# A change to a kernel

A Trainium2 kernel in Tile. Each change is traced through the code before it is run; then its result is given, and at the end why.

## The inputs

From the reference program:

~~~python
D_MODEL = 1024
BATCH = 1
SEQ = 128
DEPTH = 2
DEC_BATCH = 1
DEC_SEQ = 1024
PAST_LEN = 128
GRID_W = 64
HEAD_DIM = 64
A_HEADS = 8
A_KV_HEADS = 2
A_GROUP = A_HEADS // A_KV_HEADS
B_HEADS = 4
WINDOW = 128
BLOCK = 128
N_BAND = -(-WINDOW // BLOCK)
ROPE_BASE = 10000.0
ATT_SIZES = [A_HEADS * HEAD_DIM, A_KV_HEADS * HEAD_DIM, A_KV_HEADS * HEAD_DIM,
             B_HEADS * 2 * HEAD_DIM, B_HEADS * 2 * HEAD_DIM, B_HEADS * 2 * HEAD_DIM]
ATT_IN = sum(ATT_SIZES)
ATT_OUT = A_HEADS * HEAD_DIM + B_HEADS * 2 * HEAD_DIM
D_RNN = 1280
RNN_BLOCKS = 10
RNN_BW = D_RNN // RNN_BLOCKS
CONV_W = 4
CONV_LEFT = (CONV_W - 1) // 2
RGLRU_C = 8.0
D_FF = 4 * D_MODEL
N_ATT = (DEPTH + 1) // 2
N_REC = DEPTH // 2
EPS = 1e-6
SCALE = HEAD_DIM ** -0.5
NEG = -1e30
kernel_name = 'hybrid_diffusion_prefix_step'
F32 = jnp.float32
~~~

The reference program's inputs, by name, type and shape:

~~~text
x_prompt: float32 [1, 128, 1024]
x_sample: float32 [1, 1024, 1024]
cache_a_k: float32 [1, 1, 128, 2, 64]
cache_a_v: float32 [1, 1, 128, 2, 64]
cache_b_k: float32 [1, 1, 128, 4, 128]
cache_b_v: float32 [1, 1, 128, 4, 128]
state_fwd: float32 [1, 1, 1280]
state_bwd: float32 [1, 1, 1280]
c: float32 [1, 1024]
c_ctx: float32 [1024]
norm1: float32 [2, 1024]
norm2: float32 [2, 1024]
w_ada: float32 [2, 1024, 6144]
b_ada: float32 [2, 6144]
w_mlp1: float32 [2, 1024, 4096]
w_mlp2: float32 [2, 4096, 1024]
att_w_in: float32 [1, 1024, 2304]
att_w_out: float32 [1, 1024, 1024]
att_sink: float32 [1, 8]
att_lam_qk: float32 [1, 4, 64]
att_subln: float32 [1, 128]
rec_w_in: float32 [1, 1024, 2560]
rec_conv_w: float32 [1, 4, 1280]
rec_conv_b: float32 [1, 1280]
rec_w_a: float32 [1, 2, 10, 128, 128]
rec_b_a: float32 [1, 2, 1280]
rec_w_x: float32 [1, 2, 10, 128, 128]
rec_b_x: float32 [1, 2, 1280]
rec_lam: float32 [1, 2, 1280]
rec_w_out: float32 [1, 1280, 1024]
final_norm: float32 [1024]
~~~

## The kernel

This version passes the check below. Parts that the changes do not touch are left out, as marked.

~~~python
from contextlib import ExitStack
import concourse.bass as bass
import concourse.tile as tile
from concourse import bass_isa, mybir
from concourse._compat import with_exitstack
F32 = mybir.dt.float32
F16 = mybir.dt.float16
BF16 = mybir.dt.bfloat16
I32 = mybir.dt.int32
AF = mybir.ActivationFunctionType
ALU = mybir.AluOpType
AX = mybir.AxisListType.X
PSUM = bass.MemoryType.PSUM
DRAM = bass.MemoryType.DRAM
P = 128
D = 1024
# ... lines 17 to 19 left out
NT = LAT + CTX
CH = ((0, 512), (512, 1024), (1024, 1152))
STREAM = (0, 0, 1)
BLKS = ((0, 1, 2, 3), (4, 5, 6, 7), (8,))
SEG = ((0, LAT), (LAT, NT))
NRB = 10
DRNN = NRB * P
DFF = 4096
EPS = 1e-6
SCALE = 64 ** -0.5
LAM_INIT = 0.2
WCH = 2048
class Net:
    def __init__(self, ctx, tc, a, outs):
        self.tc, self.nc, self.a, self.o = tc, tc.nc, a, outs
        self.ctx = ctx
        pool = self.pool = lambda n, b, **k: ctx.enter_context(tc.tile_pool(name=n, bufs=b, **k))
        self.c = pool("const", 1)
        self.sm = pool("small", 6)
        self.hk = pool("hk", 1)
# ... lines 40 to 52 stand in the diff
        return self.acc.tile([P, 1536], F32, tag=f"acc{i}", name=f"acc{i}")
    def pow2(self, q, mx, top):
        v = self.nc.vector
        qi = q.bitcast(I32)
        v.tensor_scalar(q[:, 0:1], mx, 1e-12, None, op0=ALU.max)
        v.tensor_scalar(qi[:, 0:1], qi[:, 0:1], 0x7F800000, None, op0=ALU.bitwise_and)
        v.tensor_scalar(qi[:, 0:1], qi[:, 0:1], -1.0, float((253 + top) << 23), op0=ALU.mult, op1=ALU.add)
        v.tensor_scalar(qi[:, 1:2], qi[:, 0:1], -1.0, float(254 << 23), op0=ALU.mult, op1=ALU.add)
    def absmax(self, out, src, nfree=None):
# ... lines 62 to 79 stand in the diff
            nc.scalar.activation(hi, src, AF.Copy)
            (eng or nc.vector).tensor_tensor(lo, src, hi, op=ALU.subtract)
        else:
            nc.scalar.activation(hi, src, AF.Copy, scale=s)
            nc.vector.scalar_tensor_tensor(lo, src, s, hi, op0=ALU.mult, op1=ALU.subtract)
    def wset(self, pool, name, size, stg, pairs, **kw):
        self.stg, self.wp, self.wsize = pool("stg" + name, stg, **kw), pool("wp" + name, pairs, **kw), size
# ... lines 87 to 93 stand in the diff
        n = kt * m
        q = self.sm.tile([P, 3], F32, tag="wq", name="wq", bufs=8)
        self.absmax(q[:, 2:3], st[:, :n])
        self.pow2(q, q[:, 2:3], 15)
        hi = self.wp.tile([P, self.wsize], F16, tag="hi", name="hi")
        lo = self.wp.tile([P, self.wsize], F16, tag="lo", name="lo")
        self.split(hi[:, :n], lo[:, :n], st[:, :n], q[:, 0:1])
        r = lambda t: t[:, :n].rearrange("p (k m) -> p k m", k=kt)
        return r(hi), r(lo), q
    def chunk(self, w, c0):
        return Chunk(self, w[:, c0:c0 + P].rearrange("(k p) m -> p k m", p=P))
    def wcols(self, w, c0, n):
        return self.load_w(w[:, c0:c0 + n].rearrange("(k p) m -> p k m", p=P), KD, n)
    def mm(self, out, w, h, chunks, start, stop):
        nc = self.nc
        for p, (wi, hj) in enumerate(((0, 0), (0, 1), (1, 0))):
            for a, b in chunks:
                nc.tensor.matmul(out[:, a:b], w[wi], h[hj][:, a:b], start=start and p == 0, stop=stop and p == 2)
    def gemm(self, out, ws, hs, chunks=CH):
        n = len(ws)
        for k in range(n):
            self.mm(out, ws[k], hs[k], chunks, k == 0, k == n - 1)
    def setup(self):
        nc, a = self.nc, self.a
        ctx, tc = self.ctx, self.tc
        self.ident = self.ctile(P, "ident")
# ... lines 120 to 125 stand in the diff
            return r0 + n
        with tc.tile_pool(name="rows", bufs=1) as rp:
            def to_cols(name, aps):
                t = rp.tile([P, P], F32, tag=name, name=name)
                r = 0
                for ap in aps:
                    r = rows(t, r, ap)
                ps = self.bank()
                nc.tensor.transpose(ps[:, :r], t[:r, :], self.ident[:r, :r])
                o = self.ctile(r, name + "T")
                nc.vector.tensor_copy(o, ps[:, :r])
                return o
            tl = lambda ap: ap.rearrange("a (n p) -> (a n) p", p=P)
            p0 = to_cols("p0", [tl(a["c"]), tl(a["c_ctx"].rearrange("(a f) -> a f", a=1)), tl(a["norm1"]), tl(a["norm2"]),
                                tl(a["final_norm"].rearrange("(a f) -> a f", a=1)),
                                a["att_subln"], tl(a["state_fwd"][:, 0]), tl(a["state_bwd"][:, 0])])
            self.norm = {(1, 0): p0[:, 16:24], (1, 1): p0[:, 24:32], (2, 0): p0[:, 32:40], (2, 1): p0[:, 40:48]}
# ... lines 143 to 156 left out
            nc.vector.tensor_scalar(e, e, 1.0, None, op0=ALU.add)
            nc.vector.reciprocal(e, e)
            self.sc = self.ctile([P, KD, 32], "sc")
# ... lines 160 to 163 left out
        self.mod = [self.ctile([P, 48, 2], f"mod{l}") for l in range(2)]
        self.sp = self.small_prep()
    def small_prep(self):
        nc = self.nc
        v = nc.vector
        t = self.ctile([P, 4, 20], "spt")
        z, e, s, w = (t[:, i] for i in range(4))
        lam = self.rlam
        out = self.ctile([P, 2, 20], "sp")
        nc.scalar.activation(z, lam, AF.Abs)
        nc.scalar.activation(e, z, AF.Exp, scale=-1.0)
        v.tensor_scalar(s, e, 2.0, None, op0=ALU.add)
        v.reciprocal(s, s)
        v.tensor_tensor(s, s, e, op=ALU.mult)
        v.tensor_tensor(w, s, s, op=ALU.mult)
        acc = e
        v.memset(acc, 2.0 / 17.0)
        for n in (15, 13, 11, 9, 7, 5, 3, 1):
            v.tensor_tensor(acc, acc, w, op=ALU.mult)
            v.tensor_scalar(acc, acc, 2.0 / n, None, op0=ALU.add)
        v.tensor_tensor(acc, acc, s, op=ALU.mult)
        v.tensor_scalar(z, lam, -1.0, 0.0, op0=ALU.mult, op1=ALU.max)
        v.tensor_tensor(acc, acc, z, op=ALU.add)
# ... lines 187 to 193 stand in the diff
        per = n // 512
        ps = None
        for k in range(KD):
            st = []
# ... lines 198 to 210 stand in the diff
        src = tr.rearrange("p (s g z) -> p g s z", s=4, g=4)
        b = self.bada[l][:, 16 * third:16 * third + 16].rearrange("p (g s) -> p g s", s=4)
        for c in range(2):
            nc.vector.tensor_tensor(m[:, :, :, c], src[:, :, :, c], b, op=ALU.add)
        yield
    def norm_params(self, l, which):
        nc = self.nc
        v = nc.vector
        o = 0 if which == 1 else 24
        shift, scale = self.mod[l][:, o:o + 8, :], self.mod[l][:, o + 8:o + 16, :]
        key = f"n{l}{which}"
        AB = self.ctile([P, 2, KD, 2], "AB" + key)
        z = self.ctile(8, "z" + key)
        A, B = AB[:, 0], AB[:, 1]
        g = self.norm[which, l].unsqueeze(2).to_broadcast([P, KD, 2])
        v.scalar_tensor_tensor(A, scale, 1.0, g, op0=ALU.add, op1=ALU.mult)
# ... lines 227 to 231 left out
        v.tensor_tensor(z[:, 5:6], z[:, 3:4], t[:, 3:4], op=ALU.add)
        v.tensor_tensor(z[:, 2:3], z[:, 3:4], z[:, 4:5], op=ALU.add)
# ... lines 234 to 237 left out
    def rstd_cols(self, key):
        return self.ctile(9, "rstd" + key)
    def norm_chunk(self, X, c, rst, A, B, tp):
# ... lines 241 to 243 left out
        rb = self.bank()
        for i, blk in enumerate(BLKS[c]):
            nc.tensor.matmul(rb[:, i * P:(i + 1) * P], rst[:, blk:blk + 1].to_broadcast([P, P]), self.ident, start=True, stop=True)
        for k in range(KD):
# ... lines 248 to 252 left out
            nc.vector.scalar_tensor_tensor(lo[:, a:b], u[:, :n], B[:, k, s:s + 1], hi[:, a:b], op0=ALU.add, op1=ALU.subtract)
    def new_h(self, n=KD, pool=None):
        hs = []
        for k in range(n):
            p = self.hk if k < 8 else pool
            t = p.tile([P, 2, NT], F16, tag=f"hk{k}", name=f"hk{k}")
            hs.append((t[:, 0], t[:, 1]))
        return hs
    def finish_chunk(self, X, sq, rst, c, m, tp):
# ... lines 262 to 266 left out
        else:
# ... lines 268 to 270 left out
            eng.tensor_tensor(sq[:, a:b], sq[:, a:b], t[:, :n], op=ALU.add)
        if m == KD - 1:
            ps = self.bank()
# ... lines 274 to 277 left out
            nb = len(bl)
            nc.vector.tensor_scalar(v[:, :nb], ps[:, :nb], 1.0 / D, EPS, op0=ALU.mult, op1=ALU.add)
            self.rsqrt(rst[:, bl[0]:bl[0] + nb], v[:, :nb], nb)
    def residual(self, X, plan, xin, last, sq, rst, tp):
        nc = self.nc
        def evac(ps, m, gc, c):
            a, b = CH[c]
            s = STREAM[c]
            nc.vector.scalar_tensor_tensor(X[:, m, a:b], ps[:, a:b], gc[:, s:s + 1], xin(m)[:, a:b], op0=ALU.mult, op1=ALU.add)
        def evac_all(ps, m, gc):
            for s, (a, b) in enumerate(SEG):
                nc.vector.scalar_tensor_tensor(X[:, m, a:b], ps[:, a:b], gc[:, s:s + 1], xin(m)[:, a:b], op0=ALU.mult, op1=ALU.add)
        ntail = 2 if last else 0
        for ent in plan[:len(plan) - ntail]:
            m, ws, hs, gc = ent()
            ps = self.acct()
            self.gemm(ps, ws, hs)
            evac_all(ps, m, gc)
            if last:
                for c in range(3):
                    self.finish_chunk(X, sq, rst, c, m, tp)
        if last:
            tail = [e() for e in plan[-2:]]
            pss = [self.acct() for _ in tail]
            for c in range(3):
                for ps, (m, ws, hs, gc) in zip(pss, tail):
                    self.gemm(ps, ws, hs, chunks=CH[c:c + 1])
                    evac(ps, m, gc, c)
                    self.finish_chunk(X, sq, rst, c, m, tp)
    def mlp(self, l, X, np_, sq, rst, tp, hp):
# ... lines 308 to 310 left out
        A, B, z, gate = np_
        NG = DFF // 512
        def up(g):
            G = [None] * 4
            Ws = [self.wcols(w1, g * 512 + c * 256, 256) for c in range(2)]
            y = self.sm.tile([P, 10], F32, tag="mz", name="mz", bufs=4)
# ... lines 317 to 331 left out
            def wk(c, m):
                hi, lo, _ = Ws[c]
                return [(hi[:, k, m * P:(m + 1) * P], lo[:, k, m * P:(m + 1) * P]) for k in range(KD)]
            if g == 0:
                pss = [self.acct() for _ in range(2)]
                for ch in range(3):
                    for m in range(2):
                        self.gemm(pss[m], wk(0, m), self.h, chunks=CH[ch:ch + 1])
                for m in range(2):
                    evac(pss[m], m, y[:, 4:5])
            for c in range(1 if g == 0 else 0, 2):
                for m in range(2):
                    ps = self.acct()
# ... lines 345 to 347 left out
        def down(g, G, y):
            plan = []
            for c in range(2):
                hi, lo, q = self.load_w(w2[g * 512:(g + 1) * 512, c * 512:c * 512 + 512].rearrange("(k p) m -> p k m", p=P), 4, 512)
                gc = self.sm.tile([P, 4, 2], F32, tag="gc", name="gc", bufs=4)
                iv = self.small(1, "iv")
                v.tensor_tensor(iv, y[:, 6:7], q[:, 1:2], op=ALU.mult)
                v.tensor_scalar(gc, gate[:, 4 * c:4 * c + 4, :], iv, None, op0=ALU.mult)
                for m in range(4):
                    ws = [(hi[:, k, m * P:(m + 1) * P], lo[:, k, m * P:(m + 1) * P]) for k in range(4)]
                    plan.append(lambda t=(4 * c + m, ws, G, gc[:, m, :]): t)
            self.residual(X, plan, lambda m: X[:, m], g == NG - 1, sq, rst, tp)
        prev = None
        for g in range(NG + 1):
            cur = up(g) if g < NG else None
            if prev:
                down(g - 1, *prev)
            prev = cur
# ... lines 366 to 372 stand in the diff
        A, B, z, gate = np_
        w_in = a["att_w_in"][0]
        H2 = z[:, 2:3]
        invh = z[:, 1:2]
        KW = NT + CTX
        pool = lambda n, b: es.enter_context(tc.tile_pool(name=n, bufs=b))
        one = pool("a1", 1)
        two = pool("a2", 2)
        cs_t = one.tile([P, 2, LAT], F32, tag="rope", name="rope")
        nc.sync.dma_start(out=cs_t, in_=a["consts"][:, 3 * P:3 * P + 2 * LAT].rearrange("p (a t) -> p a t", a=2))
        cos, sin = cs_t[:, 0], cs_t[:, 1]
        tmp = lambda: two.tile([P, KW], F32, tag="t", name="t", bufs=1)
        mk = tmp()[:, :2 * P].rearrange("p (a t) -> p a t", a=2)
        nc.sync.dma_start(out=mk, in_=a["consts"][:, P:3 * P].rearrange("p (a t) -> p a t", a=2))
        mkb = one.tile([P, 3, P], BF16, tag="mkb", name="mkb")
        v.tensor_copy(mkb[:, 0:2], mk)
# ... lines 389 to 396 left out
        v.tensor_reduce(lz[:, 0:2], lp, axis=AX, op=ALU.add)
        nc.scalar.activation(lz[:, 0:2], lz[:, 0:2], AF.Exp)
        v.tensor_tensor(lz[:, 2:3], lz[:, 0:1], lz[:, 1:2], op=ALU.subtract)
        v.tensor_scalar(lz[:, 2:3], lz[:, 2:3], LAM_INIT, None, op0=ALU.add)
        nc.scalar.activation(lz[:, 3:4], lz[:, 2:3], AF.Abs)
        v.tensor_scalar(lz[:, 3:4], lz[:, 3:4], 1.0, None, op0=ALU.add)
# ... lines 403 to 408 left out
        def cached(n, c0, w):
            t = two.tile([P, P], F32, tag="ck", name="ck")
# ... lines 411 to 419 left out
        def bound(q, wq, mult, cache, top):
            v.tensor_scalar(q[:, 2:3], wq[:, 2:3], H2, 32.0 * mult, op0=ALU.mult, op1=ALU.mult)
            if cache is not None:
# ... lines 423 to 432 left out
        res = {}
        col = {"va": 640, "ka": 512, "qa": 0, "vb": 1792, "kb": 1280, "qb": 768}
        todo = [("ka", 0), ("va", 0), ("qa", 0), ("vb", 0), ("kb", 0), ("qb", 0)]
        for h in range(1, 4):
            todo += [("kb", h), ("qb", h), ("qa", h), ("vb", h)]
        chunks = [self.chunk(w_in, col[k] + P * h) for k, h in todo]
        prepared = {}
        def prep(i):
            ch = chunks[i]
            yield
            ch.peak()
            yield
            yield
            ch.bits()
            yield
            ch.high()
            yield
            ch.low()
            yield
        post = []
        def rope(t, lat, sl):
            t2 = two.tile([P, 512], F32, tag="t2", name="t2", bufs=1)
            l2 = lat[:, sl]
            v.stream_shuffle(t2, l2, mask=[(i + 16) % 32 for i in range(32)])
            nc.gpsimd.tensor_tensor(l2, l2, cos[:, sl], op=ALU.mult)
            nc.gpsimd.tensor_tensor(t2, t2, sin[:, sl], op=ALU.mult)
            nc.gpsimd.tensor_tensor(l2, l2, t2, op=ALU.add)
        def parts(n, t, key, q, out, cn, c0, pool_, tag, bufs, done):
            off = CTX if key else 0
            lat = t[:, off:off + LAT]
            if key:
                ckt = cached(cn, c0, P)
            yield
            rope(t, lat, slice(0, 512))
# ... lines 467 to 473 stand in the diff
                o = two.tile([P, P], F32, tag="ko", name="ko", bufs=1)
                nc.scalar.activation(o, ps[:, P:2 * P], AF.Copy, scale=q[:, 1:2])
                nc.sync.dma_start(out=out, in_=o)
            yield
            yield
            H = two.tile([P, 2, KW], F16, tag="HL", name="HL", bufs=1)
            nc.scalar.activation(H[:, 0, :n], t[:, :n], AF.Copy)
            nc.gpsimd.tensor_tensor(H[:, 1, :n], t[:, :n], H[:, 0, :n], op=ALU.subtract)
            yield
            yield
            r = []
            for x in range(2):
                rows = slice(64 * x, 64 * x + 64)
                T = pool_.tile([P, 2 if key else 1, n], F16, tag=f"{tag}{x}", name=f"{tag}{x}", bufs=bufs)
                for p in range(2):
                    nc.sync.dma_start(out=T[64 * p:64 * p + 64, :, :], in_=H[rows, :, :n] if key else H[rows, p:p + 1, :n])
                r.append(T)
            done(r)
        def tail(i, ps, q):
            kind, h = todo[i]
            if kind[0] == "v":
                V = (one if kind == "va" else two).tile([P, 2, 10, P], F16, tag=kind, name=kind)
# ... lines 496 to 498 left out
                t = two.tile([P, P], F32, tag="vo", name="vo", bufs=1)
# ... lines 500 to 502 left out
                res[kind, h] = V
                yield
# ... lines 505 to 512 left out
                    v.tensor_scalar(oq[:, 6:7], self.subln, oq[:, 3:4], 1.0 - LAM_INIT, op0=ALU.mult, op1=ALU.mult)
                else:
                    ivo = one.tile([P, 1], F32, tag=f"ivo{h}", name=f"ivo{h}")
                    v.tensor_tensor(ivo, inv_sw, q[:, 1:2], op=ALU.mult)
                    res["ivo", h] = ivo
            else:
                key = kind[0] == "k"
                off = CTX if key else 0
                t = tmp()
                nc.scalar.activation(t[:, off:off + NT], ps[:, :NT], AF.Copy, scale=q[:, 3:4])
                if not key:
                    s = one.tile([P, 1], F32, tag=f"cs{kind}{h}", name=f"cs{kind}{h}")
                    kq = res["q", "k" + kind[1], 0 if kind == "qa" else h]
                    v.tensor_scalar(s, q[:, 1:2], kq[:, 1:2], SCALE, op0=ALU.mult, op1=ALU.mult)
                    res["cs", kind, h] = s
                def done(r):
                    res[kind, h] = r
# ... lines 530 to 535 stand in the diff
            for _ in prep(0):
                pass
            rest = None
            for i, (kind, h) in enumerate(todo):
                W = chunks[i]
                nxt = prep(i + 1) if i + 1 < len(chunks) else iter(())
                q = one.tile([P, 4], F32, tag=f"q{kind}{h}", name=f"q{kind}{h}")
                res["q", kind, h] = q
                isv = kind[0] == "v"
# ... lines 545 to 553 stand in the diff
                                for p, (x, y) in enumerate(((0, 0), (1, 0), (0, 1))):
                                    nc.tensor.matmul(ps[:, blk * P:(blk + 1) * P], self.h[kk][x][:, blk * P:(blk + 1) * P], W.v[y][:, kk, :],
# ... lines 556 to 565 stand in the diff
                    for _ in rest:
                        pass
                rest = tail(i, ps, q)
                next(rest)
            for _ in rest:
                yield
        def otile():
            return two.tile([P, 2, 512], F16, tag="ot", name="ot", bufs=2)
        def stile():
            return two.tile([P, 2 * NT], F32, tag="S", name="S", bufs=3)
        def transposed(W, nb):
            WT = two.tile([P, 18, P], F16, tag="WT", name="WT")
            nc.sync.dma_start_transpose(out=WT[:, :nb, :], in_=W)
            return WT
        class UnitA:
            def __init__(u, j, n):
                u.j, u.n, u.g = j, n, j // 2
                if n == 8:
                    u.pieces, u.vbl, u.masks = [(0, 9 * P, P)], [9], []
                else:
                    b0, b1 = max(0, n - 1), min(7, n + 1)
                    u.pieces = [(0, 0, P), (P, P + b0 * P, (b1 - b0 + 1) * P)]
                    u.vbl = [0] + [1 + b for b in range(b0, b1 + 1)]
                    u.masks = ([(P, 0)] if n > 0 else []) + ([(P + (b1 - b0) * P, 1)] if n < 7 else [])
                u.nb = len(u.vbl)
# ... lines 591 to 597 stand in the diff
                for x in range(2):
                    q = Q[x][:, 0, n * P:(n + 1) * P]
                    o0 = 512 * x
                    for i, (d0, s0, w) in enumerate(u.pieces):
                        ms = u.masks if i == len(u.pieces) - 1 else []
                        for p in range(2):
# ... lines 604 to 609 stand in the diff
                v.tensor_scalar(st[:, 2:4], st[:, 0:2], -1.0, None, op0=ALU.mult)
                v.tensor_tensor(st[:, 4:6], sink[:, 2 * j:2 * j + 2], st[:, 0:2], op=ALU.subtract)
            def exps(u):
                st = u.st
# ... lines 614 to 624 stand in the diff
                flat = S.rearrange("p x n -> p (x n)")
                nc.scalar.activation(W[:, :2 * nk], flat, AF.Copy)
                nc.gpsimd.tensor_tensor(W[:, 2 * nk:], flat, W[:, :2 * nk], op=ALU.subtract)
# ... lines 628 to 639 stand in the diff
                ot = res["ota"]
                oc = P * (u.n % 4)
                self.split(ot[:, 0, oc:oc + P], ot[:, 1, oc:oc + P], po[:, :P], oq[:, 5:6])
                if u.n in (3, 7, 8):
                    a0, b0 = CH[gi]
                    nc.sync.dma_start(out=oD[u.j, :, :, a0:b0], in_=ot[:, :, :b0 - a0])
        class UnitB:
            def __init__(u, h, n):
                u.h, u.n = h, n
                u.k0, u.nk, u.vbl = (9 * P, P, [9]) if n == 8 else (0, NT, list(range(9)))
# ... lines 650 to 667 stand in the diff
                st = u.st
                v.reciprocal(st[:, 6:8], st[:, 4:6])
                v.tensor_tensor(st[:, 6:8], st[:, 6:8], lw, op=ALU.mult)
                nc.gpsimd.tensor_scalar(u.S[:, 1], u.S[:, 1], st[:, 7:8], 1.0, op0=ALU.mult, op1=ALU.mult)
            def weights(u):
                S, nk = u.S, u.nk
                v.scalar_tensor_tensor(S[:, 0], S[:, 0], u.st[:, 6:7], S[:, 1], op0=ALU.mult, op1=ALU.add)
                W = two.tile([P, 2 * NT], F16, tag="W", name="W")[:, :2 * nk]
                nc.scalar.activation(W[:, :nk], S[:, 0], AF.Copy)
                nc.gpsimd.tensor_tensor(W[:, nk:], S[:, 0], W[:, :nk], op=ALU.subtract)
# ... lines 678 to 687 stand in the diff
                Ot, ss = res["Ot"], res["ss"]
# ... lines 689 to 704 stand in the diff
                self.split(ot[:, 0, :b0 - a0], ot[:, 1, :b0 - a0], pt[:, :nb * P], oq[:, 6:7])
                nc.sync.dma_start(out=oD[4 + u.h, :, :, a0:b0], in_=ot[:, :, :b0 - a0])
# ... lines 707 to 714 stand in the diff
            if lead >= 3:
                return
            want = 32 * (4 * per + i + 1) // 34
            while hold.get(lead, 0) < min(want, 32):
                hold[lead] = hold.get(lead, 0) + 1
# ... lines 720 to 756 stand in the diff
        v.tensor_copy(inv_o, oq[:, 4:5])
        return oD, inv_o
    def recurrent(self, np_):
        nc, a, tc = self.nc, self.a, self.tc
        v = nc.vector
        A, B, z, gate = np_
        w_in = a["rec_w_in"][0]
        invh = z[:, 1:2]
        yD = self.dram.tile([NRB, P, 2, NT], F16, tag="yD", name="yD")
        yq = self.ctile([P, NRB, 3], "yq")
        fin = self.ctile([P, 2, NRB], "fin")
        XW = NT + 6
        with ExitStack() as es:
            pool = lambda n, b: es.enter_context(tc.tile_pool(name=n, bufs=b))
            one = pool("r1", 1)
            two = pool("r2", 2)
            eps = one.tile([P, 1], F32, tag="lneps", name="lneps")
            v.memset(eps, 1e-18)
            def wk(W, m):
                hi, lo, _ = W
                return [(hi[:, k, m * P:(m + 1) * P], lo[:, k, m * P:(m + 1) * P]) for k in range(KD)]
            def xr_tile(n, ps, q, c):
                sc = self.small(1, "xsc")
                v.tensor_tensor(sc, invh, q[:, 1:2], op=ALU.mult)
                xp = two.tile([P, XW], F32, tag="xp", name="xp")
# ... lines 782 to 787 left out
                xc = two.tile([P, XW], F32, tag="xc", name="xc", bufs=1)
                w = lambda j: self.convw[j][:, n:n + 1]
                nc.scalar.activation(xc[:, :L], xp[:, 0:L], AF.Identity, scale=w(0), bias=self.convb[:, n:n + 1])
                v.scalar_tensor_tensor(xc[:, :L], xp[:, 1:1 + L], w(1), xc[:, :L], op0=ALU.mult, op1=ALU.add)
                v.scalar_tensor_tensor(xc[:, :L], xp[:, 2:2 + L], w(2), xc[:, :L], op0=ALU.mult, op1=ALU.add)
                xx = two.tile([P, NT], F32, tag="xx", name="xx")
                v.scalar_tensor_tensor(xx[:, :LAT], xp[:, 3:3 + LAT], w(3), xc[:, :LAT], op0=ALU.mult, op1=ALU.add)
                v.scalar_tensor_tensor(xx[:, LAT:], xp[:, LAT + 6:LAT + 6 + CTX], w(3), xc[:, LAT + 3:LAT + 3 + CTX], op0=ALU.mult, op1=ALU.add)
                return xx
            def gates(n, xx):
                gw = two.tile([P, 4, P], F32, tag="gw", name="gw")
# ... lines 799 to 802 left out
                for d in range(2):
                    t = two.tile([P, 4, NT], F32, tag="gt", name="gt", bufs=3)
                    for x in range(2):
                        ps = self.acct()
                        for a0, b0 in CH:
                            nc.tensor.matmul(ps[:, a0:b0], gw[:, 2 * d + x], xx[:, a0:b0], start=True, stop=True)
                        nc.scalar.activation(t[:, x], ps[:, :NT], AF.Sigmoid, bias=(self.rba, self.rbx)[x][d][:, n:n + 1])
                    T.append(t)
# ... lines 811 to 815 left out
                for d in range(2):
# ... lines 817 to 821 left out
                    v.scalar_tensor_tensor(y, r, 1.0, y, op0=ALU.add, op1=ALU.mult)
# ... lines 823 to 827 left out
                    for si, (a0, b0) in enumerate(SEG):
                        init = s0 if si == 0 else 0.0
                        if d == 0:
                            v.tensor_tensor_scan(r[:, a0:b0], e[:, a0:b0], y[:, a0:b0], init, op0=ALU.mult, op1=ALU.add)
                        else:
                            rv = lambda ap: ap[:, a0:b0][:, ::-1]
                            v.tensor_tensor_scan(rv(r), rv(e), rv(y), init, op0=ALU.mult, op1=ALU.add)
                    pos = NT - 1 if d == 0 else LAT
                    nc.gpsimd.tensor_copy(fin[:, d, n:n + 1], r[:, pos:pos + 1])
                hs = two.tile([P, NT], F32, tag="hs", name="hs", bufs=3)
                nc.gpsimd.tensor_tensor(hs, T[0][:, 0], T[1][:, 0], op=ALU.add)
                return hs
            def gate_tile(n, ps, q, hs):
                sc = self.small(1, "xsc")
                v.tensor_tensor(sc, invh, q[:, 1:2], op=ALU.mult)
                g = two.tile([P, NT], F32, tag="gg", name="gg")
# ... lines 844 to 847 left out
                yt = two.tile([P, 2, NT], F16, tag="yt", name="yt")
# ... lines 849 to 852 left out
            rw = self.ctile([P, 5, 3], "rw")
            def w_out_max(c):
                st, _ = self.stage(a["rec_w_out"][0][c * 256:(c + 1) * 256, :].rearrange("(k p) m -> p k m", p=P), 2, D)
                self.absmax(rw[:, c, 2:3], st)
                self.pow2(rw[:, c, 0:2], rw[:, c, 2:3], 15)
            def do_xr(n):
# ... lines 859 to 861 left out
                if n == 0:
                    pss = [self.acct() for _ in range(2)]
                    for ch in range(3):
                        for mm in range(2):
                            self.gemm(pss[mm], wk(Wx[0], mm), self.h, chunks=CH[ch:ch + 1])
                    self._first = pss
                if n < 2:
                    ps = self._first[n]
                else:
                    ps = self.acct()
                    self.gemm(ps, wk(Wx[c], m), self.h)
                hs[n] = gates(n, xr_tile(n, ps, Wx[c][2], c))
            def do_gate(n):
# ... lines 875 to 877 left out
                ps = self.acct()
                self.gemm(ps, wk(Wg[c], m), self.h)
                gate_tile(n, ps, Wg[c][2], hs.pop(n))
# ... lines 881 to 887 left out
            pk = self.ctile([P, NRB + 2], "pk")
# ... lines 889 to 892 left out
            v.tensor_scalar(cc.bitcast(I32), inv_c.bitcast(I32), -1.0, float(254 << 23), op0=ALU.mult, op1=ALU.add)
            ws = self.ctile([P, NRB], "rws")
            v.tensor_scalar(ws, yq[:, :, 1], cc, None, op0=ALU.mult)
            for d in range(2):
                ps = self.bank()
# ... lines 898 to 902 left out
    def run(self):
# ... lines 904 to 909 left out
        self.wset(lambda n, b, **k: wa.enter_context(tc.tile_pool(name=n, bufs=b, **k)), "a", 1024, 3, 2)
        wa_set = self.stg, self.wp, self.wsize
        with ExitStack() as es:
            self.wset(lambda n, b, **k: es.enter_context(tc.tile_pool(name=n, bufs=b, **k)), "0", 2048, 4, 1)
            for _ in self.ada(0, 0):
                pass
# ... lines 916 to 918 left out
        with tc.tile_pool(name="xt", bufs=1) as xp, tc.tile_pool(name="xu", bufs=3) as tp:
            X = xp.tile([P, KD, NT], F32, tag="X", name="X")
            ss = self.ctile(9, "ss0")
            for c in range(3):
                for blk in BLKS[c]:
                    xt = xp.tile([P, D], F32, tag="xt", name="xt", bufs=6)
                    src = a["x_prompt"][0] if blk == 8 else a["x_sample"][0, blk * P:(blk + 1) * P, :]
                    nc.sync.dma_start(out=xt, in_=src)
                    jk = tp.tile([P, D], F32, tag="jk", name="jk", bufs=2)
                    nc.scalar.activation(jk, xt, AF.Square, accum_out=ss[:, blk:blk + 1])
                    ps = self.acct()
# ... lines 930 to 935 left out
                b0, nb = BLKS[c][0], len(BLKS[c])
                vv = self.small(4, "var")
                v.tensor_scalar(vv[:, :nb], ss[:, b0:b0 + nb], 1.0 / D, EPS, op0=ALU.mult, op1=ALU.add)
                self.rsqrt(rst[:, b0:b0 + nb], vv[:, :nb], nb)
# ... lines 940 to 942 left out
        self.ada_todo = [(0, 1), (0, 2), (1, 0), (1, 1), (1, 2)]
# ... lines 944 to 959 left out
        def out_proj(X, hs, colsof, gate, inv, xin, sq, rst, tp):
            def entry(m):
                ws, q = colsof(m)
                gc = self.sm.tile([P, 2], F32, tag="gco", name="gco", bufs=8)
# ... lines 964 to 967 left out
        with tc.tile_pool(name="X0", bufs=1, side="right") as xp, tc.tile_pool(name="u0", bufs=3, side="right") as tp:
# ... lines 969 to 971 left out
            with tc.tile_pool(name="xk0", bufs=4) as kp:
# ... lines 973 to 982 left out
            self.wset(lambda n, b, **k: wm.enter_context(tc.tile_pool(name=n, bufs=b, **k)), "m", 2048, 2, 4)
# ... lines 984 to 989 left out
            with tc.tile_pool(name="mlp0", bufs=2) as mp, tc.tile_pool(name="hid0", bufs=9) as hp:
# ... lines 991 to 997 left out
        with tc.tile_pool(name="X1", bufs=1) as xp, tc.tile_pool(name="u1", bufs=3) as tp:
# ... lines 999 to 1001 left out
            with tc.tile_pool(name="xk1", bufs=4) as kp, tc.tile_pool(name="y1", bufs=1) as yp:
# ... lines 1003 to 1007 left out
                def cols(m):
                    st, sv = self.stage(w_out[:, m * P:(m + 1) * P].rearrange("(k p) m -> p k m", p=P), NRB, P)
                    hi = self.wp.tile([P, self.wsize], F16, tag="hi", name="hi")
                    lo = self.wp.tile([P, self.wsize], F16, tag="lo", name="lo")
                    for k in range(NRB):
                        sl = slice(k * P, (k + 1) * P)
                        self.split(hi[:, sl], lo[:, sl], st[:, sl], ws[:, k:k + 1])
# ... lines 1015 to 1020 left out
            with tc.tile_pool(name="mlp1", bufs=2) as mp, tc.tile_pool(name="hid1", bufs=9) as hp:
                self.mlp(1, X, np4, sq, rst5, Two(mp, tp), hp)
            with tc.tile_pool(name="fin", bufs=3) as fp:
# ... lines 1024 to 1026 left out
                for c in range(3):
                    for blk in BLKS[c]:
                        ps = self.acct()
                        for k in range(KD):
                            nc.tensor.matmul(ps[:, k * P:(k + 1) * P], X[:, k, blk * P:(blk + 1) * P], dg[:, k], start=True, stop=True)
                        ot = fp.tile([P, D], F32, tag="of", name="of")
# ... lines 1033 to 1037 left out
class Chunk:
    def __init__(self, net, ap):
        self.net, self.ap = net, ap
    def load(self):
        self.st, _ = self.net.stage(self.ap, KD, P)
    def peak(self):
        n = self.net
        self.q = n.sm.tile([P, 3], F32, tag="wq", name="wq", bufs=8)
        n.absmax(self.q[:, 2:3], self.st[:, :D])
    def bits(self):
        self.net.pow2(self.q, self.q[:, 2:3], 15)
    def high(self):
        n = self.net
        self.hi = n.wp.tile([P, n.wsize], F16, tag="hi", name="hi")
        n.nc.scalar.activation(self.hi[:, :D], self.st[:, :D], AF.Copy, scale=self.q[:, 0:1])
    def low(self):
        n = self.net
        lo = n.wp.tile([P, n.wsize], F16, tag="lo", name="lo")
        n.nc.vector.scalar_tensor_tensor(lo[:, :D], self.st[:, :D], self.q[:, 0:1], self.hi[:, :D], op0=ALU.mult, op1=ALU.subtract)
        self.v = [t[:, :D].rearrange("p (k m) -> p k m", k=KD) for t in (self.hi, lo)]
class Two:
    def __init__(self, t, rest):
        self.t, self.rest = t, rest
    def tile(self, *args, **kw):
        return (self.t if kw.get("tag") == "t" else self.rest).tile(*args, **kw)
# ... lines 1063 to 1065 left out
_INS = ["x_prompt", "x_sample", "cache_a_k", "cache_a_v", "cache_b_k", "cache_b_v", "state_fwd", "state_bwd", "c", "c_ctx",
        "norm1", "norm2", "w_ada", "b_ada", "w_mlp1", "w_mlp2", "att_w_in", "att_w_out", "att_sink", "att_lam_qk", "att_subln",
# ... lines 1068 to 1104 left out
~~~

## The check

Each version is built for the chip and then run in the instruction-level simulator with its race detector on. The run must end, and the outputs must be finite and agree with the reference within bounds. A version can fail by a data race, a semaphore race, a deadlock, NaN or inf, wrong values, a read of memory that it has not written, or a refusal by the build. The simulator fills memory that was never written with NaN and refuses most reads of bytes that still belong to an earlier tile. Tile gives a tile its slot at its first write; tiles of one tag take their slots in the order in which the code first writes them, while other ready work may be reordered; a deadlock over slots is found when the kernel is built.

## Change 1, to the kernel above

~~~diff
--- before.py
+++ after.py
@@ -40,13 +40,17 @@
         self.dram = pool("dram", 1, space=DRAM)
         self.acc = pool("acc", 1, space=PSUM)
         self.turn = 0
-        self.pss = pool("pss", 2, space=PSUM)
+        self.loads = self.nc.sync
+        self.pss = pool("pss", 1, space=PSUM)
+        self.bturn = 0
     def small(self, n=8, tag="s8"):
         return self.sm.tile([P, n], F32, tag=tag, name=tag)
     def ctile(self, n, name, dt=F32):
         return self.c.tile([P, n] if isinstance(n, int) else n, dt, tag=name, name=name)
-    def bank(self):
-        return self.pss.tile([P, 512], F32, tag="bank", name="bank")
+    def bank(self, i=None):
+        if i is None:
+            i = self.bturn = 1 - self.bturn
+        return self.pss.tile([P, 512], F32, tag=f"bank{i}", name=f"bank{i}")
     def acct(self, i=None):
         if i is None:
             i = self.turn = 1 - self.turn
@@ -62,18 +66,17 @@
         t = self.small(2, "am")
         self.nc.vector.tensor_reduce(t[:, 0:1], src, axis=nfree or AX, op=ALU.max, apply_absolute_value=True)
         self.nc.gpsimd.partition_all_reduce(out, t[:, 0:1], channels=P, reduce_op=bass_isa.ReduceOp.absmax)
+    def rsqrt_guess(self, y, v, n):
+        self.nc.gpsimd.tensor_tensor(y, v, self.mhalf[:, :n], op=ALU.pow)
+    def rsqrt_step(self, y, v, n):
+        e = self.nc.vector
+        b = self.sm.tile([P, 12], F32, tag="rsq", name="rsq")[:, :n]
+        e.tensor_tensor(b, y, y, op=ALU.mult)
+        e.scalar_tensor_tensor(b, b, -0.5, v, op0=ALU.mult, op1=ALU.mult)
+        e.scalar_tensor_tensor(y, b, 1.5, y, op0=ALU.add, op1=ALU.mult)
     def rsqrt(self, y, v, n):
-        e = self.nc.vector
-        t = self.sm.tile([P, 2, 12], F32, tag="rsq", name="rsq")
-        hv, b = t[:, 0, :n], t[:, 1, :n]
-        yi = y.bitcast(I32)
-        e.tensor_scalar(hv, v, -0.5, None, op0=ALU.mult)
-        e.tensor_scalar(yi, v.bitcast(I32), 1, None, op0=ALU.logical_shift_right)
-        e.tensor_scalar(yi, yi, -1.0, float(0x5F3759DF), op0=ALU.mult, op1=ALU.add)
-        for _ in range(3):
-            e.tensor_tensor(b, y, y, op=ALU.mult)
-            e.tensor_tensor(b, b, hv, op=ALU.mult)
-            e.scalar_tensor_tensor(y, b, 1.5, y, op0=ALU.add, op1=ALU.mult)
+        self.rsqrt_guess(y, v, n)
+        self.rsqrt_step(y, v, n)
     def split(self, hi, lo, src, s=None, eng=None):
         nc = self.nc
         if s is None:
@@ -87,7 +90,7 @@
     def stage(self, ap, kt, m):
         st = self.stg.tile([P, self.wsize], F32, tag="st", name="st")
         v = st[:, :kt * m].rearrange("p (k m) -> p k m", k=kt)
-        self.nc.sync.dma_start(out=v, in_=ap)
+        self.loads.dma_start(out=v, in_=ap)
         return st, v
     def load_w(self, ap, kt, m):
         st, _ = self.stage(ap, kt, m)
@@ -120,6 +123,8 @@
         nc.sync.dma_start(out=self.ident, in_=a["consts"][:, 0:P])
         self.ones = self.ctile(2, "ones")
         nc.vector.memset(self.ones, 1.0)
+        self.mhalf = self.ctile(12, "mhalf")
+        nc.vector.memset(self.mhalf, -0.5)
         def rows(t, r0, ap):
             n = ap.shape[0]
             nc.sync.dma_start(out=t[r0:r0 + n, :], in_=ap)
@@ -187,7 +192,7 @@
         v.tensor_scalar(out[:, 0], acc, 8.0, None, op0=ALU.mult)
         v.tensor_scalar(out[:, 1], acc, -8.0, None, op0=ALU.mult)
         return out
-    def ada(self, l, third):
+    def ada(self, l, third, bank=None):
         nc = self.nc
         w = self.a["w_ada"][l]
         n = self.wsize // 1024 * 1024
@@ -198,13 +203,14 @@
             for f in range(0, 2048, n):
                 st.append(self.stage(w[k * P:(k + 1) * P, third * 2048 + f:third * 2048 + f + n].rearrange("p (a m) -> p a m", a=1), 1, n)[0])
             yield
-            ps = ps or self.bank()
+            ps = ps or self.bank(bank)
             for g in range(4):
                 nc.tensor.matmul(ps[32 * g:32 * g + 32, :], self.sc[:, k, :], st[g // per][:, 512 * (g % per):512 * (g % per) + 512],
                                  start=k == 0, stop=k == KD - 1, tile_position=(0, 32 * g))
         t = self.stg.tile([P, self.wsize], F32, tag="st", name="st")[:, :512]
         nc.scalar.activation(t, ps, AF.Copy)
-        tr = self.bank()
+        yield
+        tr = self.bank(bank)
         for s in range(4):
             nc.tensor.transpose(tr[:, s * P:(s + 1) * P], t[:, s * P:(s + 1) * P], self.ident)
         m = self.mod[l][:, 16 * third:16 * third + 16, :].rearrange("p (g s) c -> p g s c", s=4)
@@ -366,7 +372,10 @@
     def attention(self, np_):
         with ExitStack() as es:
             es.enter_context(self.tc.manual_schedule())
-            return self.attention_in_order(es, np_)
+            self.loads = self.nc.scalar
+            r = self.attention_in_order(es, np_)
+            self.loads = self.nc.sync
+            return r
     def attention_in_order(self, es, np_):
         nc, a, tc = self.nc, self.a, self.tc
         v = nc.vector
@@ -467,7 +476,7 @@
             yield
             rope(t, lat, slice(512, 1024))
             if key:
-                ps = self.bank()
+                ps = self.bank(0)
                 nc.tensor.transpose(ps[:, 0:P], ckt, self.ident)
                 nc.tensor.transpose(ps[:, P:2 * P], t[:, KW - CTX:KW], self.ident)
                 nc.scalar.activation(t[:, 0:CTX], ps[:, 0:P], AF.Copy, scale=q[:, 0:1])
@@ -530,6 +539,10 @@
                 out = None if not key else nak if kind == "ka" else nbk[:, P * h:P * h + P]
                 yield from parts(KW if key else NT, t, key, q, out, kind[1] + "_k", P * h,
                                  one if kind == "ka" else two, kind, 1 if kind == "ka" else 2, done)
+        parts_due = []
+        def parts_now():
+            while parts_due:
+                next(parts_due.pop(0), None)
         def projections():
             for i in range(2):
                 chunks[i].load()
@@ -545,9 +558,9 @@
                 cmx = {"ka": cm[:, 4:5], "kb": cm[:, 5:6], "va": cm[:, 6:7], "vb": cm[:, 7:8]}.get(kind)
                 bound(q, W.q, 1.0 if isv else 2.0, cmx, 15)
                 ps = self.acct(1)
-                if i + 2 < len(chunks):
-                    chunks[i + 2].load()
                 for k in range(KD):
+                    if k == 6 and i + 2 < len(chunks):
+                        chunks[i + 2].load()
                     if isv:
                         for blk in ((0, 1), (2,), (3,), (4,), (5,), (6,), (7,), (8,))[k]:
                             for kk in range(KD):
@@ -556,10 +569,11 @@
                                                      start=kk == 0 and p == 0, stop=kk == KD - 1 and p == 2)
                     else:
                         self.mm(ps, (W.v[0][:, k], W.v[1][:, k]), self.h[k], CH, k == 0, k == KD - 1)
-                    next(nxt, None)
+                    parts_due.append(nxt)
                     if rest:
-                        next(rest, None)
+                        parts_due.append(rest)
                     yield
+                parts_now()
                 for _ in nxt:
                     pass
                 if rest:
@@ -591,7 +605,7 @@
                 u.nk = u.nb * P
             def scores(u):
                 j, n, nk = u.j, u.n, u.nk
-                K, Q, css = res["ka", 0][u.g], res["qa", j], res["cs", "qa", j]
+                K, Q = res["ka", 0][u.g], res["qa", j]
                 u.S = stile()[:, :2 * nk].rearrange("p (x n) -> p x n", x=2)
                 u.st = st = two.tile([P, 8], F32, tag="stA", name="stA", bufs=4)
                 ps = self.acct(0)
@@ -604,6 +618,9 @@
                             nc.tensor.matmul(ps[:, o0 + d0:o0 + d0 + w], q, K[:, p, s0:s0 + w], start=p == 0, stop=p == 1 and not ms)
                         for mi, (d, which) in enumerate(ms):
                             nc.tensor.matmul(ps[:, o0 + d:o0 + d + P], mkb[:, 2], mkb[:, which], start=False, stop=mi == len(ms) - 1)
+                u.ps = ps
+            def peak(u):
+                j, nk, st, ps, css = u.j, u.nk, u.st, u.ps, res["cs", "qa", u.j]
                 for x in range(2):
                     v.tensor_scalar(u.S[:, x], ps[:, 512 * x:512 * x + nk], css, sink[:, 2 * j + x:2 * j + x + 1],
                                     op0=ALU.mult, op1=ALU.max, accum_out=st[:, x:x + 1])
@@ -614,11 +631,13 @@
                 nc.scalar.activation(st[:, 4:6], st[:, 4:6], AF.Exp)
                 for x in range(2):
                     nc.scalar.activation(u.S[:, x], u.S[:, x], AF.Exp, bias=st[:, 2 + x:3 + x], accum_out=st[:, 6 + x:7 + x])
-            def weights(u):
-                st, nk, S = u.st, u.nk, u.S
+            def norm(u):
+                st = u.st
                 v.tensor_tensor(st[:, 4:6], st[:, 4:6], st[:, 6:8], op=ALU.add)
                 v.tensor_scalar(st[:, 4:6], st[:, 4:6], 2.0 ** -14, None, op0=ALU.mult)
                 v.reciprocal(st[:, 4:6], st[:, 4:6])
+            def weights(u):
+                st, nk, S = u.st, u.nk, u.S
                 W = two.tile([P, 2 * NT], F16, tag="W", name="W")[:, :4 * nk]
                 for x in range(2):
                     nc.scalar.activation(S[:, x], S[:, x], AF.Copy, scale=st[:, 4 + x:5 + x])
@@ -628,12 +647,15 @@
                 u.WT = transposed(W, 4 * u.nb)
             def out(u):
                 nb, g, V = u.nb, u.g, res["va", 0]
-                po = self.bank()
+                po = res["po"] = self.bank(0)
                 for i, vb in enumerate(u.vbl):
                     for p, (wv, vv) in enumerate(((0, 0), (1, 0), (0, 1))):
                         for x in range(2):
                             nc.tensor.matmul(po[64 * x:64 * x + 64, :P], V[:, vv, vb, 64 * g:64 * g + 64], u.WT[:, (wv * 2 + x) * nb + i, :],
                                              start=i == 0 and p == 0, stop=i == nb - 1 and p == 2, tile_position=(0, 64 * x))
+                u.po = po
+            def store(u):
+                po = u.po
                 gi = min(u.n // 4, 2)
                 if u.n % 4 == 0:
                     res["ota"] = otile()
@@ -650,18 +672,19 @@
                 u.nb = len(u.vbl)
             def scores(u, x):
                 h, n, nk, k0 = u.h, u.n, u.nk, u.k0
-                Q, K, css = res["qb", h], res["kb", h], res["cs", "qb", h]
+                Q, K = res["qb", h], res["kb", h]
                 if x == 0:
                     u.S = stile()[:, :2 * nk].rearrange("p (x n) -> p x n", x=2)
                     u.st = two.tile([P, 8], F32, tag="stB", name="stB", bufs=4)
-                st, S = u.st, u.S
-                ps = self.acct(0)
+                u.ps = ps = self.acct(0)
                 for p in range(2):
                     for a0, b0 in CH:
                         b0 = min(b0, nk)
                         if a0 < b0:
                             nc.tensor.matmul(ps[:, a0:b0], Q[x][:, 0, n * P:(n + 1) * P], K[x][:, p, k0 + a0:k0 + b0], start=p == 0, stop=p == 1)
-                v.tensor_scalar(S[:, x], ps[:, :nk], css, None, op0=ALU.mult, op1=ALU.max, accum_out=st[:, x:x + 1])
+            def exps(u, x):
+                st, S = u.st, u.S
+                v.tensor_scalar(S[:, x], u.ps[:, :u.nk], res["cs", "qb", u.h], None, op0=ALU.mult, op1=ALU.max, accum_out=st[:, x:x + 1])
                 v.tensor_scalar(st[:, 2 + x:3 + x], st[:, x:x + 1], -1.0, None, op0=ALU.mult)
                 nc.scalar.activation(S[:, x], S[:, x], AF.Exp, bias=st[:, 2 + x:3 + x], accum_out=st[:, 4 + x:5 + x])
             def mid(u):
@@ -678,10 +701,13 @@
                 u.WT = transposed(W, 2 * u.nb)
             def out(u):
                 nb, V, i = u.nb, res["vb", u.h], u.n % 4
-                po = self.bank()
+                po = res["po"][:, P:2 * P]
                 for bi, vb in enumerate(u.vbl):
                     for p, (wv, vv) in enumerate(((0, 0), (1, 0), (0, 1))):
                         nc.tensor.matmul(po[:, :P], u.WT[:, wv * nb + bi, :], V[:, vv, vb, :], start=bi == 0 and p == 0, stop=bi == nb - 1 and p == 2)
+                u.po = po
+            def store(u):
+                i, po = u.n % 4, u.po
                 if i == 0:
                     res["Ot"] = two.tile([P, 4, P], F32, tag="Ot", name="Ot", bufs=1)
                     res["ss"] = two.tile([P, 12], F32, tag="ss", name="ss")
@@ -689,16 +715,22 @@
                 nc.scalar.activation(Ot[:, i], po[:, :P], AF.Copy, scale=res["ivo", u.h])
                 jk = two.tile([P, P], F32, tag="jk", name="jk", bufs=1)
                 nc.scalar.activation(jk, Ot[:, i], AF.Square, accum_out=ss[:, i:i + 1])
-            def norm(u):
-                if u.n not in (3, 7, 8):
-                    return
-                nb = u.n % 4 + 1
-                Ot, ss = res["Ot"], res["ss"]
-                v.tensor_scalar(ss[:, 4:4 + nb], ss[:, 0:nb], 1.0 / P, EPS, op0=ALU.mult, op1=ALU.add)
-                self.rsqrt(ss[:, 8:8 + nb], ss[:, 4:4 + nb], nb)
-                pt = self.bank()
+            def last(u):
+                return u.n in (3, 7, 8)
+            def norm0(u):
+                u.cnt = nb = u.n % 4 + 1
+                u.Ot, u.ss = res["Ot"], res["ss"]
+                v.tensor_scalar(u.ss[:, 4:4 + nb], u.ss[:, 0:nb], 1.0 / P, EPS, op0=ALU.mult, op1=ALU.add)
+                self.rsqrt_guess(u.ss[:, 8:8 + nb], u.ss[:, 4:4 + nb], nb)
+            def norm1(u):
+                nb, Ot, ss = u.cnt, u.Ot, u.ss
+                self.rsqrt_step(ss[:, 8:8 + nb], ss[:, 4:4 + nb], nb)
                 for i in range(nb):
                     v.tensor_scalar(Ot[:, i], Ot[:, i], ss[:, 8 + i:9 + i], None, op0=ALU.mult)
+            def norm2(u):
+                nb, Ot = u.cnt, u.Ot
+                pt = self.bank(0)
+                for i in range(nb):
                     nc.tensor.transpose(pt[:, i * P:(i + 1) * P], Ot[:, i], self.ident)
                 a0, b0 = CH[u.n // 4]
                 ot = otile()
@@ -707,8 +739,9 @@
         pr = projections()
         for _ in range(7 * KD):
             next(pr)
+            parts_now()
         us = [(UnitA(h, n), UnitB(h, n)) for h in range(4) for n in range(9)]
-        ada = (x for t in self.ada_todo for x in self.ada(*t))
+        ada = (x for t in self.ada_todo for x in self.ada(*t, bank=1))
         hold = {}
         def slices(p, i):
             lead, per = divmod(p, 9)
@@ -720,37 +753,53 @@
                 next(pr, None)
         N = len(us)
         unit = lambda i, x: us[i][x] if 0 <= i < N else None
-        for p in range(N + 2):
+        for p in range(N + 4):
             a0, a1, a2 = (unit(p - i, 0) for i in range(3))
-            b0, b1, b2 = (unit(p - i, 1) for i in range(3))
+            b0, b1, b2, b3 = (unit(p - i, 1) for i in range(4))
             if p == 27:
                 for _ in pr:
-                    pass
+                    parts_now()
+                parts_now()
             if b0:
                 b0.scores(0)
             if a1:
+                a1.norm()
                 a1.weights()
+            if b0:
+                b0.exps(0)
+            slices(p, 0)
             if a2:
                 a2.out()
-            slices(p, 0)
             if b1:
                 b1.weights()
             if b0:
                 b0.scores(1)
+                b0.exps(1)
             slices(p, 1)
             if b2:
                 b2.out()
             if a0:
                 a0.scores()
+                a0.peak()
             if b0:
                 b0.mid()
+            if a2:
+                a2.store()
+            if b3 and b3.last():
+                b3.norm1()
+            if b2:
+                b2.store()
+            parts_now()
             if a0:
                 a0.exps()
-            if b2:
-                b2.norm()
             slices(p, 2)
             slices(p, 3)
+            if b3 and b3.last():
+                b3.norm2()
+            if b2 and b2.last():
+                b2.norm0()
             next(ada, None)
+            parts_now()
         for _ in ada:
             pass
         inv_o = self.ctile(1, "inv_o")
~~~

### Trace

1. The diff, in order.
   - `pss` goes from 2 bufs to 1, with tags `bank0` and `bank1`; `bank(i)` can name one.
   - `rsqrt` becomes a GpSimd `pow` guess plus one Vector step; tag `rsq` becomes [P, 12]; new constant `mhalf`.
   - `stage` issues on `self.loads`, which is Sync outside attention and Scalar inside it.
   - `ada` takes a bank and gains a yield before its transposes.
   - `parts` uses `bank(0)`. `parts_due` and `parts_now` defer the generator steps. `chunks[i + 2].load()` moves to k == 6.
   - UnitA splits into scores/peak, norm/weights and out/store. UnitB splits into scores/exps, out/store and norm0/norm1/norm2, and its `po` becomes columns 128 to 256 of UnitA's bank tile.
   - The main loop is reordered, runs N + 4 trips, and calls norm1 and norm2 on `b3`, one trip later than the unit's store.

2. PSUM space. `acc0` and `acc1` are 1536 fp32 each, 3 banks each; `bank0` and `bank1` take one each. The total is 8 of 8 banks, so the space fits.

3. `rsqrt`. The guess reads `v` and `mhalf[:, :n]`, both in SBUF, so GpSimd touches no PSUM. `mhalf` is memset in `setup`, right after `ones` and before `rows` is defined. Widths are at most 12: `nb` is at most 4 here. The Vector step computes y(1.5 - 0.5 v y²), the right Newton step. The Trainium skill does not say how accurate `pow` is, but the step would improve a close guess. Nothing fails here.

4. Two groups in one bank. UnitA writes `po[64x:64x+64, :P]` in bank0 and finishes its stop flags before `b2.out()` begins. UnitB's first matmul has start=True, which the Trainium skill's PSUM page says clears written bits and not data over the bank and quadrants. UnitA's sums are complete, so its data survive, and UnitB's columns are disjoint. Does another `bank(0)` fall between `a2.out()` and `b2.store()`? In `parts` it sits in the third advance of `rest`, appended at k = 1. The slices are n = 1..32 with want = 16s//17, and k = 1 is at n = 2, 10, 18, 26, positions i = 2, 2, 3, 3. Each is drained by the `parts_now` at the end of the trip. A chunk boundary at n = 9 (i = 1) only flushes k = 7 steps. No intruder appears.

5. Staging on Scalar. With the "a" set (width 1024, 3 slots), `ada` holds two `st` tiles across a trip and a chunk holds one. Can the k == 6 load wait for a `low` that is traced later? k = 6 is at n = 7, 15, 23, 31. At n = 7 (p = 1, i = 3) `low` of chunk 8 is pending, from n = 6 at i = 2. The load of chunk 9 then waits for either that `low` or the `ada` matmuls of the same trip. The `ada` matmuls are PE work that needs only bank1 and data already loaded, so a slot comes free. `high` was emitted earlier, at the middle `parts_now`. At n = 23 and 31 the `low` is already traced. At p = 10, where `norm2` adds a Scalar op after the load, `ada` has just finished a third and holds no tile. No cycle here, as far as the printed set holds; which set attention uses is on a left-out line.

6. Deferred work around projections. `parts_now(); for _ in nxt` finishes `hi` and `lo` before the chunk's first matmul, and `for _ in rest` finishes `t` before the next `tmp()`. Order holds.

7. UnitB's `Ot`. The line in `store` is `res["Ot"] = two.tile([P, 4, P], F32, tag="Ot", name="Ot", bufs=1)`, run when `i == 0`. Its first write is `nc.scalar.activation(Ot[:, i], po[:, :P], AF.Copy, scale=res["ivo", u.h])`. Before the change `norm` ran after `out` in the same trip, so the last read of `Ot` came before the next group's `out`. Now the reads are spread out. For unit 3:
   - p = 5: `b2.store()` fills `Ot[:, 3]`; `b2.norm0()` at the trip's end reads `ss`.
   - p = 6: `b3.norm1()` scales `Ot[:, 0..3]`; then `b2.store()` for unit 4, with i = 0, makes the new `Ot`; only after `slices(p, 3)` does `b3.norm2()` transpose the old `Ot`.
   
   Does the new tile's first write come before the old tile's last read? It does: the transposes `nc.tensor.transpose(pt[:, i * P:(i + 1) * P], Ot[:, i], self.ident)` use `u.Ot`, the old tile, in the one slot. So unit 4's Scalar copy waits for these transposes.

8. Can PE run ahead and do those transposes, freeing the slot? They write `pt = self.bank(0)`, tag `bank0`, one slot. Its holder is the tile that `a2.out()` of p = 6 made as `res["po"]`, which UnitB unit 4 also uses through `res["po"][:, P:2 * P]`. That tile is free only after its last reader. One of its readers is unit 4's Scalar copy of step 7, which reads `po[:, :P]`. So:
   - the copy into the new `Ot` waits for the old `Ot` to be released by norm2's transposes;
   - those transposes wait for `bank0` to be released by that same copy.
   
   Both are single-slot tags, and bank1 is not an alternative since `bank(0)` names the tag. The cycle closes whatever the timing or queue order. The first writes of `bank0` keep code order, so `pt` cannot be placed before `po` either.

9. Repetition. Units 7 then 8 at p = 10 and units 8 then 9 at p = 11 (b2.n = 0, i = 0) meet the same pattern. At p = 6 it is certain, since `b3.last()` is true for n = 3 and unit 4 always takes the i == 0 branch. `ss` uses the pool's default of 2 slots and does not share the problem.

10. Weighing. Staging on Scalar and the shared bank tile both close. The forecast rests on the cycle between tags `Ot` and `bank0` at p = 6. It needs no unusual timing and would be met when the slots are assigned, before any value is computed. The expected first failure is a deadlock found at the build.

Verdict before the run: it deadlocks (chance of passing: 4 in 100).

### Result

The version deadlocked.

~~~text
DeadlockException: Deadlock detected!
Tile acc1_2980 (needed by I-2981, InstMatmult from kernel.py::114) is waiting for a slot of tag 'acc1' (without tag= or offset=, a tile's tag is its name) of pool 'acc' (bufs=1); all of that tag's slots are held by acc1_2443.
Tile Ot_2955 (needed by I-2957, InstActivation from kernel.py::715) is waiting for a slot of tag 'Ot' (without tag= or offset=, a tile's tag is its name) of pool 'a2' (bufs=1); all of that tag's slots are held by Ot_2070.
If the tiles on a line above must be live at the same time, raise bufs= for their tag or give some of them another tag.
  line 1150, in kernel: with tile.TileContext(nc) as tc:
~~~

## Trying a fix

Step 7 with step 8 already found this cycle. The message's Ot_2955, needed by Scalar copy I-2957, is unit 4's new `Ot`; Ot_2070 is the old one that `b3.norm2()` must still transpose. The acc1_2980 line likely follows: the Scalar read freeing acc1_2443 queues behind I-2957.

~~~diff
--- before.py
+++ after.py
@@ -768,5 +768,9 @@
             if b0:
                 b0.exps(0)
+            if b3 and b3.last():
+                b3.norm1()
             slices(p, 0)
+            if b3 and b3.last():
+                b3.norm2()
             if a2:
                 a2.out()
@@ -786,6 +790,4 @@
             if a2:
                 a2.store()
-            if b3 and b3.last():
-                b3.norm1()
             if b2:
                 b2.store()
@@ -795,6 +797,4 @@
             slices(p, 2)
             slices(p, 3)
-            if b3 and b3.last():
-                b3.norm2()
             if b2 and b2.last():
                 b2.norm0()
~~~

The old `Ot` and `pt` are now finished with before `a2.out()` claims `bank0` and before `b2.store()` claims the new `Ot`, without more memory. The `ot` slots needed by `norm2` are freed by stores issued in earlier trips, ahead of the transposes that wait for `WT`. The chunk load of p = 6 now precedes `norm2` on Scalar, but its slot's `low` is already traced. Later trips and the accuracy of `pow` remain untested risks. Chance of passing: 83 in 100.

The patched version passed the check.

The pass confirms that finishing the old `Ot` and `pt` before `a2.out()` cures the deadlock for the check; the patched version was not run on a chip. The moves of `norm1` and `norm2` were not tested apart. Given up is most of the work between them: only `slices(p, 0)` remains there. The load that "now precedes" `norm2` at p = 6 preceded it before the patch too. The `acc1` reading rests on left-out `tail` lines.

## Why change 1 failed

The rule comes from the message: a new tile waits while all slots of its tag are held. With one slot, the old tile's last read must therefore not itself wait for the new tile's first write. Before the change, `norm` scaled and transposed `Ot` in the trip that filled it, after the unit's `out` and before the next trip, so every read stood ahead of the next group's first copy.

On a chip. The build stops while the instructions are being ordered, so no program exists and nothing reaches a chip.

The trace in hindsight. The forecast was right. Step 7 decided it, and step 8's circle through `bank0` holds in the code, though the message names `acc1` beside `Ot`. The trace never followed the `self.acct(1)` matmul opened in `slices(6, 2)`, which stands before the late transposes in TensorE's code order.

Recounted: slices 2, 10, 18, 26 at i = 2, 2, 3, 3; unit 3 meets `norm2` at p = 6, units 7 and 8 at p = 10 and 11. Step 5 rested on left-out lines for the staging set in use. The patched version's pass supports the staging, shared-bank and `rsqrt` changes within the check.

To carry over. When a tile's last read is moved to a later pipeline trip, check whether the next tile of its tag is first written before that read in code order. If it is, and no other slot of the tag is free at that point, follow what the late reader itself waits for, other tags on its engine included.
